# A change to a kernel

A Trainium2 kernel in Tile. Each change is traced through the code before it is run; then its result is given, and at the end why.

## The inputs

From the reference program:

~~~python
D_MODEL = 1024
BATCH = 1
SEQ = 256
DEPTH = 2
GRID_W = 64
CTX_LEN = 256
EPS = 1e-6
ROPE_BASE = 10000.0
Q_BLOCK = 128
F32 = jnp.float32
ML_HEADS = 4
ML_DH = 64
ML_W = ML_HEADS * ML_DH
ML_CHUNK = 128
ML_COLS = 4 * ML_W + 4 * ML_HEADS
MLA_HEADS = 4
MLA_Q_RANK = 192
MLA_KV_RANK = 128
MLA_NOPE = 64
MLA_ROPE = 32
MLA_V = 64
MLA_W = MLA_HEADS * MLA_V
MLA_COLS = MLA_Q_RANK + MLA_KV_RANK + MLA_ROPE
SW_HEADS = 4
SW_KV_HEADS = 2
SW_DH = 64
SW_WINDOW = 128
SW_BLOCK = 128
SW_W = SW_HEADS * SW_DH
SW_COLS = (SW_HEADS + 2 * SW_KV_HEADS) * SW_DH
LRU_W = 256
LRU_BLOCKS = 4
LRU_BW = LRU_W // LRU_BLOCKS
LRU_CONV = 4
LRU_C = 8.0
LRU_COLS = 2 * LRU_W
D_IN = ML_COLS + MLA_COLS + SW_COLS + LRU_COLS
D_MIX = ML_W + MLA_W + SW_W + LRU_W
COL_SPLITS = (ML_COLS, ML_COLS + MLA_COLS, ML_COLS + MLA_COLS + SW_COLS)
D_FF = 2816
N_EXPERTS = 8
TOP_K = 2
D_FF_EXPERT = 3584
kernel_name = 'hybrid_mlstm_mla_swa_rglru_moe_dit'
~~~

The reference program's inputs, by name, type and shape:

~~~text
x: float32 [1, 256, 1024]
c: float32 [1, 1024]
ctx: float32 [1, 256, 1024]
c_ctx: float32 [1024]
ada_w: float32 [2, 1024, 6144]
ada_b: float32 [2, 6144]
norm_mix: float32 [2, 1024]
norm_ffn: float32 [2, 1024]
w_in: float32 [2, 1024, 2416]
w_out: float32 [2, 1024, 1024]
ml_gate_b: float32 [2, 16]
ml_out_norm: float32 [2, 256]
mla_q_norm: float32 [2, 192]
mla_w_uq: float32 [2, 192, 384]
mla_kv_norm: float32 [2, 128]
mla_w_ukv: float32 [2, 128, 512]
mla_q_gain: float32 [2, 96]
mla_k_gain: float32 [2, 96]
sw_q_gain: float32 [2, 64]
sw_k_gain: float32 [2, 64]
sw_sink: float32 [2, 4]
lru_conv_w: float32 [2, 4, 256]
lru_conv_b: float32 [2, 256]
lru_wa: float32 [2, 2, 4, 64, 64]
lru_ba: float32 [2, 2, 256]
lru_wx: float32 [2, 2, 4, 64, 64]
lru_bx: float32 [2, 2, 256]
lru_lam: float32 [2, 2, 256]
ffn_w13: float32 [1, 1024, 5632]
ffn_w2: float32 [1, 2816, 1024]
moe_router: float32 [1, 1024, 8]
moe_router_b: float32 [1, 8]
moe_w13: float32 [1, 8, 1024, 7168]
moe_w2: float32 [1, 8, 3584, 1024]
~~~

## The kernel

This version passes the check below. Parts that the changes do not touch are left out, as marked.

~~~python
from contextlib import ExitStack, contextmanager
from itertools import chain
import numpy as np
import concourse.bass as bass
import concourse.tile as tile
from concourse import mybir
F32 = mybir.dt.float32
F32R = mybir.dt.float32r
I32 = mybir.dt.int32
AF = mybir.ActivationFunctionType
OP = mybir.AluOpType
AX = mybir.AxisListType
PSUM = bass.MemoryType.PSUM
D = 1024
KD = 8
NT = 512
CT, LT = slice(0, 256), slice(256, 512)
SEGS = (CT, LT)
EPS = 1e-6
D_FF = 2816
FE = 3584
NE = 8
FIRST = 0
SLOTS = {7: (128,), 0: (128, 32), 1: (128,), 2: (64,), 3: (64,), 4: (64,), 5: (64,), 6: (32,)}
BEYOND = ((0, 160, 128), (1, 128, 128), (2, 64, 128), (3, 64, 64), (4, 64, 64), (5, 64, 64), (6, 32, 64), (7, 128, 128))
CONST_COLS = {
# ... lines 27 to 31 left out
OFF, SPAN = {}, {}
# ... lines 33 to 39 left out
NCONST = _o
def shape_constants():
    c = np.zeros((128, NCONST), np.float32)
    def put(name, a):
        _, _, o, w = OFF[name]
        c[:a.shape[0], o:o + w] = a
# ... lines 46 to 55 left out
    def rope(dim):
        nf = dim // 4
        fr = (np.float32(10000.0) ** (-np.arange(nf, dtype=np.float32) / np.float32(nf))).astype(np.float32)
        cs = np.ones((4, 128, dim), np.float32)
        sn = np.zeros((4, 128, dim), np.float32)
        for h, q in enumerate((rows, cols)):
            a = q.astype(np.float32)[:, None] * fr[None, :]
            co, si = np.cos(a), np.sin(a)
            o = h * dim // 2
            cs[2:, :, o:o + dim // 2] = np.concatenate([co, co], 1).reshape(2, 128, -1)
            sn[2:, :, o:o + dim // 2] = np.concatenate([-si, si], 1).reshape(2, 128, -1)
        return [x.transpose(1, 0, 2).reshape(128, -1) for x in (cs, sn)]
# ... lines 68 to 71 left out
    put("fold", np.tile(np.eye(32), (4, 1)))
# ... lines 73 to 79 left out
    put("iota", np.tile(np.arange(320), (128, 1)))
    put("idx8", np.tile(np.arange(8), (128, 1)))
    put("rev8", np.tile(8 - np.arange(8), (128, 1)))
    put("tri8", np.tile((np.arange(8)[None, :] < np.arange(8)[:, None]).reshape(1, 64), (128, 1)))
    return c
def overlap(gens, n):
    live = []
    gens = list(gens)
    i = 0
    while gens or live:
        if gens and i % n == 0:
            live.append(gens.pop(0))
        i += 1
        for g in list(live):
            if next(g, live) is live:
                live.remove(g)
        yield
class Parts:
    def __init__(self, tiles, n):
        self.tiles, self.n = tiles, n
    def run(self, k, n):
        return self.tiles[k // self.n][:, k % self.n:k % self.n + n]
    def __getitem__(self, ix):
        _, k, *rest = ix
        return self.tiles[k // self.n][(slice(None), k % self.n, *rest)]
class Net:
    def __init__(self, tc, I, out, dbg=None, stage=99):
        self.tc, self.nc, self.I, self.out, self.dbg, self.stage = tc, tc.nc, I, out, dbg or {}, stage
        self.es = ExitStack()
        self.cp = self.es.enter_context(tc.tile_pool(name="const", bufs=1))
        self.cst = {}
        self.bg, self.aside = [], set()
        self.n = self.nload = self.phase = 0
        self.spare = None
    @contextmanager
    def psum(self, name, **tags):
        with self.tc.tile_pool(name=name, bufs=1, space=PSUM) as self.ps:
            self.banks = tags
            yield
    def dump(self, name, ap, rows=None):
        if name in self.dbg:
            dst = self.dbg[name]
            self.nc.sync.dma_start(dst, ap)
    def C(self, name):
        g, o, _, w = OFF[name]
        return self.cst[g][:, o:o + w]
    def load_consts(self, group, mk):
        a, b = SPAN[group]
        self.cst[group] = mk("c_" + group, (128, b - a))
        (self.nc.scalar if group == "base" else self.nc.sync).dma_start(self.cst[group], self.I["consts"][:, a:b])
    def bank(self, tag="A"):
        self.n += 1
        if tag not in self.banks:
            tag = next(iter(self.banks))
        return self.ps.tile([128, 512], F32, name=f"bank{tag}{self.n}", tag=tag, bufs=self.banks[tag])
    def load_w(self, shape, name, *parts):
        _, K, W = shape
        n = min(K, self.load // W)
        rs = []
        for k in range(0, K, n):
# ... lines 140 to 143 left out
            else:
                r = self.wp.tile([128, m, W], F32, name=name, tag="raw", bufs=self.nraw)
# ... lines 146 to 149 left out
    def split_w(self, raw, shape, name):
        _, K, W = shape
        n = min(K, self.piece // W)
        his, los = [], []
        with self.tc.high_priority(offset=self.ahead):
            for k in range(0, K, n):
                hi = self.wp.tile([128, n, W], F32R, name=name + "h", tag="whi", bufs=self.nhl)
                lo = self.wp.tile([128, n, W], F32R, name=name + "l", tag="wlo", bufs=self.nhl)
# ... lines 158 to 176 left out
    def weights(self, shape, name, src):
        with self.tc.high_priority(offset=self.ahead):
            r = self.load_w(shape, name, (slice(None), src))
        return self.split_w(r, shape, name)
    def setup(self):
        nc, cp, I = self.nc, self.cp, self.I
        p0 = self.T2("p0", shape=(16, 128))
        p1 = self.T2("p1", shape=(128, 128))
        rr = lambda a: a.rearrange("(r p) -> r p", p=128)
        q = nc.scalar
        q.dma_start(p0[0:8], I["c"].rearrange("o (r p) -> (o r) p", p=128))
        q.dma_start(p0[8:16], rr(I["c_ctx"]))
        self.load_consts("base", lambda n, s: cp.tile(list(s), F32, name=n))
# ... lines 190 to 197 left out
        sl = self.sl = self.cp.tile([128, 16], F32, name="sl")
        self.stat = self.mp.tile([128, 8, 32], F32, name="stat")
# ... lines 200 to 208 left out
        self.pc1 = cp.tile([128, 128], F32, name="pc1")
# ... lines 210 to 212 left out
        self.mod = [cp.tile([128, 48, 2], F32, name=f"mod{l}") for l in range(2)]
        self.amod = {}
    def params(self):
        nc, cp, I = self.nc, self.cp, self.I
# ... lines 217 to 230 left out
        self.pc2 = cp.tile([128, 128], F32, name="pc2")
        self.rowp = cp.tile([128, 2, 196], F32, name="rowp")
        o = 0
        for n, a, w in (("sw_q_gain", 0, 64), ("sw_k_gain", 0, 64), ("mla_q_gain", 64, 32), ("mla_k_gain", 64, 32),
                        ("sw_sink", 0, 4)):
            s = I[n][:, a:a + w]
            g.dma_start(self.rowp[:, :, o:o + w],
                        bass.AP(tensor=s.tensor, offset=s.offset, ap=[[0, 128], [s.shape[1] if a == 0 and w in (64, 4) else 96, 2], [1, w]]))
            o += w
        yield
# ... lines 241 to 244 left out
    def load_x(self):
        nc, cp = self.nc, self.cp
        xs = [cp.tile([128, 4, NT], F32, name=f"xT{k}") for k in range(2)]
        self.xT, self.dead = [xs[k // 4][:, k % 4] for k in range(KD)], xs[1]
        self.ssq = cp.tile([128, NT], F32, name="ssq")
        srcs = [self.I["ctx"], self.I["x"]]
        raws = []
        for t in range(4):
            raws.append(self.T6(f"xin{t}", (128, D)))
            with self.tc.high_priority(offset=4000):
                nc.sync.dma_start(raws[t], srcs[t // 2][0, (t % 2) * 128:(t % 2 + 1) * 128])
        self.tsq = cp.tile([128, 4], F32, name="tsq")
        part = cp.tile([128, 4, 2], F32, name="tsqp")
# ... lines 258 to 269 left out
    def ada(self, l, g, mk, tag="C", lag=3, aside=True):
# ... lines 271 to 273 left out
        def own(eng):
            return self.tc.issue_after(self.anchor(eng)) if aside else ExitStack()
        def mark(ins):
            if aside:
                self.aside.add(ins.ins.name)
        def load(k):
            r = rs[k] = mk("adaw", (128, 1024))
            with own(nc.sync) if aside else self.tc.high_priority(offset=2000):
                mark(nc.sync.dma_start(r, src[:, k]))
        for k in range(8 + lag):
# ... lines 284 to 360 left out
    def beside(self, gen, rate):
        self.bg.append([gen, rate if isinstance(rate, tuple) else (rate, rate), 0.0])
    def anchor(self, eng):
        for i in reversed(self.nc.cur_bb.bb.instructions):
            if i.engine == eng.engine and i.name not in self.aside:
                return i
    def tick(self, n=1.0):
        self.made = self.anchor(self.nc.vector)
        for q in list(self.bg):
            q[2] += q[1][self.phase] * n
            while q[2] >= 1:
                q[2] -= 1
                if next(q[0], self) is self:
                    self.bg.remove(q)
                    break
    def finish(self):
        for q in self.bg:
            for _ in q[0]:
                pass
        self.bg = []
    def scale_mod(self, l, which, ns=2, ks=slice(0, 8)):
        if (l, which) not in self.amod:
            self.amod[l, which] = self.cp.tile([128, 8, 2], F32, name=f"am{l}{which}")
        a = self.amod[l, which][:, ks, 0:ns]
        o, g = 8 + 24 * which, l * 64 + 8 * which
        g = self.pc1[:, g:g + 8][:, ks].unsqueeze(2).to_broadcast([128, ks.stop - ks.start, ns])
        self.nc.vector.scalar_tensor_tensor(a, self.mod[l][:, o:o + 8, 0:ns][:, ks], 1.0, g, op0=OP.add, op1=OP.mult)
# ... lines 388 to 403 left out
    def split_h(self, k, h, mk):
        nc = self.nc
        hi, lo = mk(f"hh{k}", F32R), mk(f"hl{k}", F32R)
        nc.scalar.activation(hi, h, AF.Copy)
        nc.vector.tensor_tensor(lo, h, hi.bitcast(F32), op=OP.subtract)
        self.hh.append(hi)
        self.hl.append(lo)
# ... lines 411 to 442 left out
    def first_h(self, mk):
# ... lines 444 to 446 left out
        def modulated(u):
            self.scale_mod(0, 0, ks=slice(4 * u, 4 * u + 4))
            for k in range(4 * u, 4 * u + 4):
                for s in range(2):
                    v, a, b = xn[k][:, SEGS[s]], self.amod[0, 0][:, k, 1 - s:2 - s], self.mod[0][:, k, 1 - s:2 - s]
                    if s:
                        nc.scalar.activation(v, v, AF.Identity, scale=a, bias=b)
                    else:
                        nc.vector.tensor_scalar(v, v, a, b, op0=OP.mult, op1=OP.add)
                self.split_h(k, xn[k], mk)
        raw = lambda n, sh: self.T4(n, sh) if n == "adaw" else self.T2(n, shape=sh)
        scale, shift = (self.ada(0, g, raw, tag, 0, False) for g, tag in ((1, "C"), (0, "A")))
        for _ in range(8):
# ... lines 460 to 471 left out
    def square_x(self, k, c0=0):
        nc = self.nc
        if k == 0:
            nc.scalar.activation(self.ssq[:, c0:], self.xT[k][:, c0:], AF.Square)
            return
        sq = self.wp.tile([128, NT], F32, name="sqx", tag="sqx", bufs=1)
        if k == 7:
            self.sq7 = sq
        for c in SEGS:
            if c.start >= c0:
                nc.scalar.activation(sq[:, c], self.xT[k][:, c], AF.Square)
        if k < 7:
            nc.vector.tensor_tensor(self.ssq[:, c0:], self.ssq[:, c0:], sq[:, c0:], op=OP.add)
    def mm3(self, out, whi, wlo, hhi, hlo, start, stop):
        t = self.nc.tensor
        t.matmul(out, lhsT=whi, rhs=hhi, start=start, stop=False)
        t.matmul(out, lhsT=whi, rhs=hlo, start=False, stop=False)
        t.matmul(out, lhsT=wlo, rhs=hhi, start=False, stop=stop)
    N4, N6 = 5, 4
    def T2(self, name, dt=F32, shape=(128, NT)):
        return self.mp.tile(list(shape), dt, name=name, tag="t2", bufs=self.N2)
    def T4(self, name, shape):
        return self.mp.tile(list(shape), F32, name=name, tag="t4", bufs=self.N4)
    def T6(self, name, shape):
        return self.mp.tile(list(shape), F32, name=name, tag="t6", bufs=self.N6)
    def win_unit(self, l, segs, name):
        W = sum(w for _, _, w in segs)
        with self.tc.high_priority(offset=self.ahead):
            r = self.load_w([128, 8, W], name,
                            *[(slice(o, o + w),
                               self.I["w_in"][l, :, c:c + w].rearrange("(k p) c -> p k c", p=128)) for o, c, w in segs])
        return self.split_w(r, [128, 8, W], name)
    def proj_T(self, w, a, b, c0=0):
        hi, lo = w
        bk = self.bank()
        for k in range(KD):
            self.mm3(bk[0:b - a, c0:], hi[:, k, a:b], lo[:, k, a:b], self.hh[k][:, c0:], self.hl[k][:, c0:],
                     k == 0, k == KD - 1)
        self.tick()
        return bk
    def proj_T2(self, w):
        hi, lo = w
        bs = [self.bank() for _ in range(2)]
        for k in range(KD):
            for c, b in enumerate(bs):
                s = slice(c * 128, c * 128 + 128)
                t, x, y = self.nc.tensor, self.hh[k], self.hl[k]
                t.matmul(b, lhsT=hi[:, k, s], rhs=x, start=(k == 0), stop=False)
                t.matmul(b, lhsT=lo[:, k, s], rhs=x, start=False, stop=False)
                t.matmul(b, lhsT=hi[:, k, s], rhs=y, start=False, stop=(k == KD - 1))
        self.tick(2)
        return bs
    def proj_N(self, w, t, W):
        hi, lo = w
        bk = self.bank()
        T = self.nc.tensor
        s = slice(t * 128, (t + 1) * 128)
        for k in range(KD):
            T.matmul(bk[:, :W], lhsT=self.hh[k][:, s], rhs=hi[:, k, :], start=(k == 0), stop=False)
            T.matmul(bk[:, :W], lhsT=self.hh[k][:, s], rhs=lo[:, k, :], start=False, stop=False)
            T.matmul(bk[:, :W], lhsT=self.hl[k][:, s], rhs=hi[:, k, :], start=False, stop=(k == KD - 1))
        self.tick(0.5)
        return bk
    def emit_y(self, i, y, c0):
        nc = self.nc
        hi, lo = (self.yp(f"y{p}{i}", F32R, (128, NT - c0)) for p in "hl")
        nc.scalar.activation(hi, y[:, c0:], AF.Copy)
        nc.vector.tensor_tensor(lo, y[:, c0:], hi.bitcast(F32), op=OP.subtract)
        self.yh[i], self.yl[i] = hi, lo
    def rstd(self, out, ss, dim):
        V = self.nc.vector
        n = ss.shape[-1]
        x, u = (self.mp.tile([128, n], F32, name=f"nw{i}", tag=f"nw{i}", bufs=2) for i in range(2))
        yi = self.mp.tile([128, n], I32, name="nwi", tag="nwi", bufs=2)
# ... lines 546 to 553 left out
    def tables(self, l):
        nc, mp = self.nc, self.mp
# ... lines 556 to 559 left out
        sw = mp.tile([128, 192], F32, name="gsw")
# ... lines 561 to 565 left out
        self.tab = mp.tile([128, 2, 4, 192], F32, name="tab")
# ... lines 567 to 570 left out
    def mlstm_gates(self, l, gs):
        nc, mp = self.nc, self.mp
# ... lines 573 to 579 left out
        V = nc.vector
# ... lines 581 to 585 left out
        def scan(dst, d0, d1, init, op0, op1):
            V.tensor_tensor_scan(dst[0:32], d0(0, None), d1(0, None), init, op0=op0, op1=op1)
            r = dst[32:64]
            V.tensor_tensor_scan(r[:, CT][:, ::-1], d0(1, CT), d1(1, CT), init, op0=op0, op1=op1)
            V.tensor_tensor_scan(r[:, LT][:, ::-1], d0(1, LT), d1(1, LT), r[:, 0:1], op0=op0, op1=op1)
        def view(t):
            return lambda d, s: t[0:32] if d == 0 else t[32:64, s][:, ::-1]
        ones = lambda d, s: self.C("ones")[32 * d:32 * d + 32, 0:1].to_broadcast([32, 512 if d == 0 else 256])
        scan(bb, ones, view(lf), 0.0, OP.mult, OP.add)
        V.tensor_tensor(av, bi[0:64], bb, op=OP.subtract)
# ... lines 596 to 602 left out
        self.acol = mp.tile([128, 4, 64], F32, name="acol")
        self.emcol = mp.tile([128, 4, 64], F32, name="emcol")
# ... lines 605 to 609 left out
    def mlstm_consts(self):
        nc, mp = self.nc, self.mp
        self.selr = mp.tile([64, 64], F32R, name="selr")
        self.identr = mp.tile([128, 128], F32R, name="identr")
        self.maskr = mp.tile([128, 2, 2, 128], F32R, name="maskr")
        with self.tc.issue_after(self.made):
            nc.vector.tensor_copy(self.selr, self.ident[0:64, 0:64])
            nc.vector.tensor_copy(self.identr, self.ident)
            for d in range(2):
                for i in range(2):
                    nc.vector.tensor_copy(self.maskr[:, d, i], self.C("mask_b" if d else "mask_f"))
    def mlstm(self, l, full):
        nc, mp = self.nc, self.mp
        V = nc.vector
# ... lines 624 to 639 left out
        def runs(d, s, ts):
            ts = list(ts)
            out = []
            for t in ts:
                if out and out[-1][1] == t:
                    out[-1][1] = t + 1
                else:
                    out.append([t, t + 1])
            return [(a, z, *place[d, s, a]) for a, z in out]
        def decays(h):
            E = Es[h] = [self.T2(f"E{i}") for i in range(len(rows))]
# ... lines 651 to 666 left out
        def products(h):
            E = Es[h]
# ... lines 669 to 679 left out
        def values(h):
            E = Es[h]
            for d in range(2):
# ... lines 683 to 692 left out
                den = mp.tile([128, nt], F32, name="den", tag="den", bufs=4)
# ... lines 694 to 699 left out
                else:
                    tmp = mp.tile([128, nt, 64], F32, name="htmp", tag="htmp", bufs=2)
# ... lines 702 to 721 left out
        ss = mp.tile([128, nt * 4], F32, name="hss")
# ... lines 723 to 735 left out
    def items(self, i0, full, heads, sink=None):
        return [dict(i0=i0, h=h, head=hd, t=t, w=256 if t < 2 else 512, sink=sink, last=t == 3)
                for h, hd in enumerate(heads) for t in ((0, 1, 2, 3) if full else (2, 3))]
    def attend(self, items, full):
        nc, mp = self.nc, self.mp
        V = nc.vector
        c0 = 0 if full else 256
        obs = {}
        def scores(q):
# ... lines 745 to 753 left out
            nm = mp.tile([128, 4], F32, name="nm", tag="nm", bufs=8)
# ... lines 755 to 761 left out
            P = q["P"] = self.T2("P")
# ... lines 763 to 768 left out
        def turn(q, i):
            w = q["w"]
            b = self.bank("A")
            for s in range(0, w, 128):
                nc.tensor.transpose(b[:, s:s + 128], q["P"][:, s:s + 128], self.ident)
            pt = q["PT"] = self.T2("PT")
            if i % 2:
                nc.scalar.activation(pt[:, :w], b[:, :w], AF.Copy)
            else:
                V.tensor_copy(pt[:, :w], b[:, :w])
        def value(q):
            i0, h, t, w = q["i0"], q["h"], q["t"], q["w"]
            c, p = h // 2, 64 * (h % 2)
            if (i0, c) not in obs:
                obs[i0, c] = self.bank("B")
            ob = obs[i0, c]
            for s in range(w // 128):
                nc.tensor.matmul(ob[p:p + 64, t * 128:(t + 1) * 128], lhsT=q["head"][2](s), rhs=q["PT"][:, s * 128:(s + 1) * 128],
                                 start=(s == 0), stop=(s == w // 128 - 1))
            if q["last"] and p:
                self.emit_y(i0 + c, ob, c0)
# ... lines 790 to 798 left out
    def rope(self, dst, x, parts, t0, nf, tmp):
        nc = self.nc
        nt, nh, w = x.shape[1:]
        pr = lambda a: a.rearrange("p t h (a s f) -> p (t h a) s f", s=2, f=nf)
        nc.scalar.activation(pr(tmp), pr(x)[:, :, ::-1, :], AF.Copy)
        for a, z, o in parts:
            tb = lambda i: self.tab[:, i, t0:t0 + nt, o:o + w].unsqueeze(2).to_broadcast([128, nt, z - a, w])
            nc.gpsimd.tensor_tensor(tmp[:, :, a:z], tmp[:, :, a:z], tb(1), op=OP.mult)
            nc.vector.tensor_tensor(x[:, :, a:z], x[:, :, a:z], tb(0), op=OP.mult)
        nc.vector.tensor_tensor(dst, x, tmp, op=OP.add)
    def mla(self, l, full):
        nc, mp = self.nc, self.mp
        V = nc.vector
# ... lines 812 to 817 left out
        Q = self.T6("Q", (128, nq, 4, 96))
        K = self.T6("K", (128, 4, 4, 96))
# ... lines 820 to 835 left out
        kr = mp.tile([128, 4, 1, 32], F32, name="kr")
        V.tensor_copy(kr.rearrange("p t h c -> p (t h c)"), bk[:, 0:128])
        n1, n2 = 16, nq * 4
        ss = mp.tile([128, n1 + 2 * n2 + 4], F32, name="mss")
# ... lines 840 to 851 left out
        sq = mp.tile([128, 4, 32], F32, name="krsq")
# ... lines 853 to 857 left out
        def bc(a, z, w):
            return ss[:, a:z].unsqueeze(2).to_broadcast([128, z - a, w])
# ... lines 860 to 866 left out
        self.rope(kr, kr, ((0, 1, 160),), 0, 8, mp.tile([128, 4, 1, 32], F32, name="krt"))
        nc.gpsimd.tensor_copy(K[:, :, :, 64:96], kr.to_broadcast([128, 4, 4, 32]))
        yield
        gq = mp.tile([96, 1], F32, name="gq")
        V.tensor_scalar(gq, self.pc2[0:96, 70 + l:71 + l], 96.0 ** -0.5, None, op0=OP.mult)
        heads = []
        for h in range(4):
# ... lines 874 to 882 left out
            nc.scalar.activation(kT, b[0:96], AF.Copy, scale=self.pc2[0:96, 72 + l:73 + l])
            heads.append((qT, kT, (lambda s, h=h: vm[:, s, h, :])))
        self.todo[2] = self.items(2, full, heads)
        yield
    def swa(self, l, full):
        nc, mp = self.nc, self.mp
        V = nc.vector
        t0 = 0 if full else 2
        X = self.swx
        Xv = X.rearrange("p t h c -> p (t h) c")
        ss = mp.tile([128, 24], F32, name="xss")
# ... lines 894 to 923 left out
        for kv in range(2):
            for g in range(2):
                heads.append((xt[g], xt[2 + kv], (lambda s, kv=kv: self.swv[:, s, kv, :])))
        self.todo[4] = self.items(4, full, heads, self.rowp[:, l, 192:196])
        yield
    def lru_params(self, l):
        nc, mp = self.nc, self.mp
# ... lines 931 to 938 left out
        if l == 0:
            lam = self.pc2[:, 52:60]
            t = mp.tile([128, 8], F32, name="lamt")
            self.nsp = self.cp.tile([128, 2, 8], F32, name="nsp")
# ... lines 943 to 950 left out
    def lru_gates(self, l):
        nc, mp = self.nc, self.mp
        V = nc.vector
        self.uc, self.sig = [], {}
        for c in range(2):
            u = self.uT[c].rearrange("p (s t) -> p s t", s=2)
            y = self.T2(f"uc{c}", shape=(128, 2, 256))
            cw = lambda j: self.pc2[:, 16 + l * 8 + j * 2 + c:17 + l * 8 + j * 2 + c]
            cb = self.pc2[:, 32 + 2 * l + c:33 + 2 * l + c]
            V.tensor_scalar(y, u, cw(2), cb, op0=OP.mult, op1=OP.add)
# ... lines 961 to 975 left out
    def lru_scan(self, l):
        nc, mp = self.nc, self.mp
        V = nc.vector
# ... lines 979 to 991 left out
        for c, d in cd:
# ... lines 993 to 997 left out
            else:
                rv = lambda x, s: x[:, s][:, ::-1]
                V.tensor_tensor_scan(rv(h, CT), rv(a, CT), rv(b, CT), 0.0, op0=OP.mult, op1=OP.add)
                V.tensor_tensor_scan(rv(h, LT), rv(a, LT), rv(b, LT), h[:, 0:1], op0=OP.mult, op1=OP.add)
# ... lines 1002 to 1005 left out
    def lru_out(self, full):
        nc = self.nc
        c0 = 0 if full else 256
        cs = slice(c0, NT)
        for c in range(2):
            h = self.hsc[c, 0]
            nc.vector.tensor_tensor(h[:, cs], self.gg[c][:, cs], h[:, cs], op=OP.mult)
    def mixer(self, l, full):
        nc, mp = self.nc, self.mp
        A = nc.scalar.activation
        V = nc.vector
# ... lines 1017 to 1019 left out
        T = self.T2
# ... lines 1021 to 1091 left out
        rs = self.mla_rs = mp.tile([128, 8], F32, name="mrs")
# ... lines 1093 to 1156 left out
            hi, lo = self.weights([128, k1 - k0, 256], "wo", src.rearrange("(k p) c -> p k c", p=128))
            for j in range(2):
                m = 2 * u + j
                if start:
                    bs[m] = self.bank()
                for k in range(k0, k1):
                    s = slice(j * 128, j * 128 + 128)
                    self.mm3(bs[m][:, q0:], hi[:, k - k0, s], lo[:, k - k0, s], self.yh[k], self.yl[k],
                             start and k == k0, stop and k == k1 - 1)
                if start:
                    self.tick()
                if stop:
                    for sg in ((0, 1) if full else (1,)):
                        c = SEGS[sg]
                        nc.vector.scalar_tensor_tensor(self.xT[m][:, c], bs[m][:, c], self.mod[l][:, 16 + m, 1 - sg:2 - sg],
                                                       self.xT[m][:, c], op0=OP.mult, op1=OP.add)
                    self.square_x(m, q0)
        for u in range(2):
            part(u, 2, 8, True, False)
        for u in range(2):
            part(u, 0, 2, False, True)
        for u in range(2, 4):
            part(u, 0, 8, True, True)
    def ffn(self, l, fp):
        nc = self.nc
        w13, w2 = self.I["ffn_w13"][0], self.I["ffn_w2"][0]
        for f0, nf in ((0, 8), (8, 8), (16, 6)):
            uh, ul = [], []
            for p in range(nf // 2):
                c = (f0 + 2 * p) * 128
                bs = []
                for o, n in ((0, "wa"), (D_FF, "wg")):
                    hi, lo = self.weights([128, 8, 256], n, w13[:, o + c:o + c + 256].rearrange("(k p) c -> p k c", p=128))
                    if not bs and f0 + p == 0:
                        bs = self.proj_T2((hi, lo))
                        continue
                    for j in range(2):
                        s = slice(j * 128, j * 128 + 128)
                        b = self.bank()
                        for k in range(KD):
                            self.mm3(b, hi[:, k, s], lo[:, k, s], self.hh[k], self.hl[k], k == 0, k == KD - 1)
                        bs.append(b)
                        self.tick()
                for j in range(2):
                    sg = fp.tile([128, NT], F32, name="sg", tag="sg", bufs=2)
                    nc.scalar.activation(sg, bs[2 + j], AF.Silu)
                    u = fp.tile([128, NT], F32, name="u", tag="u", bufs=2)
                    nc.vector.tensor_tensor(u, bs[j], sg, op=OP.mult)
                    hi = fp.tile([128, NT], F32R, name="uh", tag="uT", bufs=18)
                    lo = fp.tile([128, NT], F32R, name="ul", tag="uT", bufs=18)
                    nc.scalar.activation(hi, u, AF.Copy)
                    nc.vector.tensor_tensor(lo, u, hi.bitcast(F32), op=OP.subtract)
                    uh.append(hi)
                    ul.append(lo)
            for q in range(4):
                hi, lo = self.weights([128, nf, 256], "w2", w2[f0 * 128:(f0 + nf) * 128, q * 256:(q + 1) * 256]
                                      .rearrange("(k p) c -> p k c", p=128))
                for j in range(2):
                    m = 2 * q + j
                    s = slice(j * 128, j * 128 + 128)
                    b = self.bank()
                    for k in range(nf):
                        self.mm3(b, hi[:, k, s], lo[:, k, s], uh[k], ul[k], k == 0, k == nf - 1)
                    for sg in range(2):
                        c = SEGS[sg]
                        nc.vector.scalar_tensor_tensor(self.xT[m][:, c], b[:, c], self.mod[l][:, 40 + m, 1 - sg:2 - sg],
                                                       self.xT[m][:, c], op0=OP.mult, op1=OP.add)
                    if f0 == 16:
                        self.square_x(m)
                    self.tick(0.7)
    U2 = 21
    def S2(self, name, dt=F32, shape=(128, NT)):
        return self.mp.tile(list(shape), dt, name=name, tag="u2", bufs=self.U2)
    def sm(self, name, shape, dt=F32):
        return self.mp.tile(list(shape), dt, name=name)
    def router(self, mp):
        nc = self.nc
        mk = lambda n, sh, dt=F32: mp.tile(list(sh), dt, name=n)
        rt, self.rb, self.rw = mk("rt", (128, 8, 8)), mk("rb", (128, 8)), mk("rw", (128, 8, 16), F32R)
        s = self.I["moe_router_b"]
        nc.sync.dma_start(rt, self.I["moe_router"][0].rearrange("(k p) e -> p k e", p=128))
        nc.sync.dma_start(self.rb, bass.AP(tensor=s.tensor, offset=s.offset, ap=[[0, 128], [1, 8]]))
        self.load_consts("moe", mk)
        nc.scalar.activation(self.rw[:, :, 0:8], rt, AF.Copy)
        nc.vector.tensor_tensor(self.rw[:, :, 8:16], rt, self.rw[:, :, 0:8].bitcast(F32), op=OP.subtract)
    def route(self):
        nc = self.nc
        V = nc.vector
        lg = self.sm("lg", (128, 2, 8))
        rw, rb = self.rw, self.rb
        b = self.bank()
        for k in range(KD):
            nc.tensor.matmul(b[0:16, 0:256], lhsT=rw[:, k], rhs=self.hh[k], start=(k == 0), stop=False)
            nc.tensor.matmul(b[0:8, 0:256], lhsT=rw[:, k, 0:8], rhs=self.hl[k], start=False, stop=(k == KD - 1))
        lt = self.sm("lt", (16, 256))
        nc.scalar.activation(lt, b[0:16, 0:256], AF.Copy)
        b = self.bank()
        for t in range(2):
            nc.tensor.transpose(b[:, t * 16:t * 16 + 16], lt[:, t * 128:(t + 1) * 128], self.ident[0:16, 0:16])
        yield
        b8 = lambda a: a.unsqueeze(1).to_broadcast([128, 2, 8])
        c8 = lambda a: a.unsqueeze(2).to_broadcast([128, 2, 8])
        b = b[:, 0:32].rearrange("p (t i e) -> p t i e", i=2, e=8)
        V.tensor_tensor(lg, b[:, :, 0], b8(rb), op=OP.add)
        V.tensor_tensor(lg, b[:, :, 1], lg, op=OP.add)
        rev = self.C("rev8")
        m = self.sm("m12", (128, 2, 2))
        oh = [self.sm(f"oh{i}", (128, 2, 8)) for i in range(2)]
        tm, mx = self.sm("tm8", (128, 2, 8)), self.sm("mx", (128, 2))
        for i in range(2):
            V.tensor_reduce(m[:, i], lg, axis=AX.X, op=OP.max)
            V.tensor_tensor(tm, lg, c8(m[:, i]), op=OP.is_equal)
            V.tensor_tensor(tm, tm, b8(rev), op=OP.mult)
            V.tensor_reduce(mx, tm, axis=AX.X, op=OP.max)
            V.tensor_tensor(oh[i], b8(rev), c8(mx), op=OP.is_equal)
            if i == 0:
                V.scalar_tensor_tensor(lg, oh[0], -3.0e38, lg, op0=OP.mult, op1=OP.add)
        g = self.sm("g12", (128, 2, 2))
        V.tensor_tensor(g[:, 1], m[:, 1], m[:, 0], op=OP.subtract)
        nc.scalar.activation(g[:, 1], g[:, 1], AF.Exp)
        V.tensor_scalar(g[:, 0], g[:, 1], 1.0, None, op0=OP.add)
        V.reciprocal(g[:, 0], g[:, 0])
        V.tensor_tensor(g[:, 1], g[:, 1], g[:, 0], op=OP.mult)
        inf = self.inf = self.sm("inf", (128, 3, 2, 8))
        V.tensor_tensor(inf[:, 0], oh[0], oh[1], op=OP.add)
        yield
        b = self.bank()
        ones = self.C("ones")
        mk = inf[:, 0]
        for t in range(2):
            nc.tensor.matmul(b[:, 0:8], lhsT=ones, rhs=mk[:, t], start=(t == 0), stop=(t == 1))
        nc.tensor.matmul(b[:, 8:16], lhsT=self.C("utri"), rhs=mk[:, 0], start=True, stop=True)
        nc.tensor.matmul(b[:, 16:24], lhsT=ones, rhs=mk[:, 0], start=True, stop=False)
        nc.tensor.matmul(b[:, 16:24], lhsT=self.C("utri"), rhs=mk[:, 1], start=False, stop=True)
        cp = self.sm("cntpos", (128, 24))
        V.tensor_copy(cp, b[:, 0:24])
        cnt = cp[:, 0:8]
        key = self.sm("key", (128, 8))
        V.tensor_copy(inf[:, 1], cp[:, 8:24].rearrange("p (t e) -> p t e", e=8))
        yield
        V.tensor_copy(key, cnt)
        V.memset(key[:, FIRST:FIRST + 1], -1.0)
        V.tensor_tensor(inf[:, 2], oh[1], c8(g[:, 1]), op=OP.mult)
        V.tensor_tensor(oh[0], oh[0], c8(g[:, 0]), op=OP.mult)
        V.tensor_tensor(inf[:, 2], inf[:, 2], oh[0], op=OP.add)
        r1, r2 = self.sm("r1", (128, 8, 8)), self.sm("r2", (128, 8, 8))
        ce = key.unsqueeze(2).to_broadcast([128, 8, 8])
        cf = key.unsqueeze(1).to_broadcast([128, 8, 8])
        V.tensor_tensor(r1, cf, ce, op=OP.is_equal)
        V.tensor_tensor(r1, r1, self.C("tri8").rearrange("p (a b) -> p a b", b=8), op=OP.mult)
        V.tensor_tensor(r2, cf, ce, op=OP.is_gt)
        V.tensor_tensor(r1, r1, r2, op=OP.add)
        rank = self.sm("rank", (128, 8))
        V.tensor_reduce(rank, r1, axis=AX.X, op=OP.add)
        ix = self.C("idx8")
        ro = self.sm("ro", (128, 8, 8))
        V.tensor_tensor(ro, ix.unsqueeze(2).to_broadcast([128, 8, 8]), rank.unsqueeze(1).to_broadcast([128, 8, 8]),
                        op=OP.is_equal)
        pk = self.sm("pk", (128, 16))
        V.tensor_tensor(r1, ro, ix.unsqueeze(1).to_broadcast([128, 8, 8]), op=OP.mult)
        V.tensor_reduce(pk[:, 0:8], r1, axis=AX.X, op=OP.add)
        V.tensor_tensor(r1, ro, cnt.unsqueeze(1).to_broadcast([128, 8, 8]), op=OP.mult)
        V.tensor_reduce(pk[:, 8:16], r1, axis=AX.X, op=OP.add)
        for a, z, n in ((0, 1, 160.0), (1, 2, 128.0), (2, 6, 64.0), (6, 7, 32.0), (7, 8, 128.0)):
            V.tensor_scalar(pk[:, 8 + a:8 + z], pk[:, 8 + a:8 + z], n, None, op0=OP.is_gt)
        V.tensor_reduce(pk[:, 8:9], pk[:, 8:16], axis=AX.X, op=OP.max)
        pi = self.sm("pi", (128, 16), I32)
        V.tensor_copy(pi[:, 0:9], pk[:, 0:9])
        why = "an expert's number, 0 to 7 by construction"
        self.reg = [nc.values_load(pi[0:1, r:r + 1], engines=[mybir.EngineType.SP], min_val=0, max_val=NE - 1,
                                   skip_runtime_bounds_check_because=why) for r in range(NE - 1)]
        self.pi = pi
        self.inf = self.sm("infr", (128, 3, 2, 8))
        rr = self.sm("rr", (128, 2, 8, 8))
        for i in range(3):
            V.tensor_tensor(rr, inf[:, i].unsqueeze(2).to_broadcast([128, 2, 8, 8]),
                            ro.unsqueeze(1).to_broadcast([128, 2, 8, 8]), op=OP.mult)
            V.tensor_reduce(self.inf[:, i], rr, axis=AX.X, op=OP.add)
        yield
    def tokens(self):
        nc = self.nc
        self.ht = [[self.sm(f"ht{p}{t}", (128, D), F32R) for t in range(2)] for p in range(2)]
        for t in range(2):
            if t:
                yield
            c = slice(t * 128, t * 128 + 128)
            for p, src in enumerate((self.hh, self.hl)):
                for hf in range(2):
                    b = self.bank()
                    for k in range(4):
                        nc.tensor.transpose(b[:, k * 128:(k + 1) * 128], src[4 * hf + k][:, c].bitcast(F32), self.ident)
                    d = self.ht[p][t][:, hf * 512:(hf + 1) * 512]
                    nc.scalar.activation(d, b, AF.Copy)
        yield
        bs = []
        for t in range(2):
            c = slice(256 + t * 128, 384 + t * 128)
            for hf in range(2):
                b = self.bank()
                for k in range(4):
                    nc.tensor.transpose(b[:, k * 128:(k + 1) * 128], self.xT[4 * hf + k][:, c], self.ident)
                bs.append(b)
        self.acc = [self.xT[0:2], self.xT[2:4]]
        for i, b in enumerate(bs):
            nc.scalar.activation(self.acc[i // 2][i % 2], b, AF.Copy)
        yield
    def gather(self, blocks, col=None):
        res = []
        for _ in self.gathering(blocks, res, col):
            pass
        return res
    def gathering(self, blocks, res, col=None):
        nc = self.nc
        high = lambda: self.tc.high_priority(offset=600)
        W = sum(n for _, _, n in blocks)
        o = 0
        with high():
            G = self.mp.tile([128, 2, 256], F32R, name="G", tag="G", bufs=2)
            for r, base, n in blocks:
                q = r if col is None else col
                for t in range(2):
                    nc.vector.tensor_scalar(G[:, t, o:o + n], self.C("iota")[:, base:base + n], self.inf[:, 1, t, q:q + 1],
                                            self.inf[:, 0, t, q:q + 1], op0=OP.is_equal, op1=OP.mult)
                gt = self.mp.tile([128, 256], F32R, name="GT", tag="GT", bufs=5)
                b = self.bank()
                for t in range(2):
                    src = G[:, t, o:o + n].bitcast(F32)
                    if n < 128:
                        g2 = self.mp.tile([128, 128 // n, n], F32, name="g2", tag="g2", bufs=2)
                        nc.vector.tensor_copy(g2, src.unsqueeze(1).to_broadcast([128, 128 // n, n]))
                        src = g2.rearrange("p a b -> p (a b)")
                    nc.tensor.transpose(b[:, t * 128:(t + 1) * 128], src, self.ident)
                nc.scalar.activation(gt, b[:, 0:256], AF.Copy)
                x = self.mp.tile([128, 8, n], F32, name="xl", tag="xl", bufs=2) if n < 128 else \
                    self.mp.tile([128, 8, 2, 128], F32R, name="xe", tag="xe", bufs=1)
                res.append(dict(r=r, o=o, n=n, gt=gt, x=x))
                o += n
        yield
        for k in range(KD):
            with high():
                b = self.bank()
                bv = b.rearrange("p (i s) -> p i s", i=2)
                for i in range(2):
                    for t in range(2):
                        nc.tensor.matmul(bv[:, i, 0:W], lhsT=self.ht[i][t][:, k * 128:(k + 1) * 128], rhs=G[:, t, 0:W],
                                         start=(t == 0), stop=(t == 1))
                for i, q in enumerate(res):
                    src, dst = bv[:, :, q["o"]:q["o"] + q["n"]], q["x"][:, k]
                    if q["n"] < 128:
                        nc.scalar.activation(dst, src[:, 0], AF.Copy)
                        nc.vector.tensor_tensor(dst, dst, src[:, 1], op=OP.add)
                    elif k % 2:
                        nc.scalar.activation(dst, src, AF.Copy)
                    else:
                        nc.vector.tensor_copy(dst, src)
            if k % 2 and k < KD - 1:
                yield
    def which(self, r):
        return bass.ds(self.reg[r], 1) if r < NE - 1 else slice(FIRST, FIRST + 1)
    def products(self, bl, out, x, w, start, stop):
        t = self.nc.tensor
        n = bl["n"]
        if n == 128:
            hi, lo = w
            for j, b in enumerate(out):
                c = slice(512 * j, 512 * j + 512)
                t.matmul(b, lhsT=x[0], rhs=hi[:, c], start=start, stop=False)
                t.matmul(b, lhsT=x[0], rhs=lo[:, c], start=False, stop=False)
                t.matmul(b, lhsT=x[1], rhs=hi[:, c], start=False, stop=stop)
            return
        h = w.shape[-1] * n // 128
        for s in range(128 // n):
            t.matmul(out[0][n * s:n * s + n, 0:h], lhsT=x, rhs=w[:, s * h:(s + 1) * h], start=start, stop=stop)
    def tile_of(self, blocks, out, x, src, early, start, stop):
        _, K, W = src.shape
        if early is None:
            with self.tc.high_priority(offset=self.ahead):
                r = self.load_w([128, K, W], "w", (slice(None), src))
        else:
            r = early
        for bl in blocks:
            if bl["n"] < 128:
                for k in range(K):
                    self.products(bl, out[id(bl)], x(bl, k), r.tiles[0][:, k], start and k == 0, stop and k == K - 1)
        if any(bl["n"] == 128 for bl in blocks):
            hi, lo = self.split_w(r, [128, K, W], "w")
            for bl in blocks:
                if bl["n"] == 128:
                    for k in range(K):
                        self.products(bl, out[id(bl)], x(bl, k), (hi[:, k], lo[:, k]), start and k == 0, stop and k == K - 1)
    def turn(self, blocks, c, w):
        nc = self.nc
        for bl in blocks:
            n = bl["n"]
            for j, u in enumerate(bl.pop("t")):
                m = 4 if n == 128 else w * n // 128 // 128
                b = self.bank()
                for f in range(m):
                    nc.tensor.transpose(b[:, f * 128:(f + 1) * 128], u[:, f * 128:(f + 1) * 128], self.ident)
# ... lines 1456 to 1462 left out
                if "u" not in bl:
                    bl["u"] = self.mp.tile([128, 28, n], F32, name=f"ut{n}", tag=f"ut{n}", bufs=64 // n)
                dst = bl["u"][:, c // 128:(c + w) // 128].rearrange("p (s f) x -> p s f x", f=m)
                nc.scalar.activation(dst, bv.rearrange("p f (s x) -> p s f x", x=n), AF.Copy)
    def expert(self, blocks, last=False):
        nc = self.nc
        V = nc.vector
        r = blocks[0]["r"]
        e = self.which(r)
        w13, w2 = self.I["moe_w13"][0][e], self.I["moe_w2"][0][e]
        channels = lambda a: a.rearrange("o (k p) c -> p (o k) c", p=128)
        todo = None
        i = 0
        for c in range(0, FE, 1024):
# ... lines 1477 to 1479 left out
            for gate in (True, False):
                out = {id(bl): [self.bank() for _ in range(w // 512 if bl["n"] == 128 else 1)] for bl in blocks}
                for u in range(KD // n):
                    o = c + (FE if gate else 0)
                    early = self.early.pop(i, None) if r == NE - 1 else None
                    self.tile_of(blocks, out, lambda bl, k: (bl["x"][:, u * n + k, 0], bl["x"][:, u * n + k, 1]) if bl["n"] == 128
                                 else bl["x"][:, u * n + k], channels(w13[:, u * n * 128:(u + 1) * n * 128, o:o + w]), early,
                                 u == 0, u == KD // n - 1)
# ... lines 1488 to 1508 left out
        def inner(f):
            def x(bl, k):
                if bl["n"] == 128:
                    hi, lo = bl["u"][(f + k) // 4]
                    return hi[:, (f + k) % 4], lo[:, (f + k) % 4]
                return bl["u"][:, f + k]
            return x
# ... lines 1516 to 1527 left out
    def scale(self, blocks, out, last):
        nc = self.nc
        V = nc.vector
# ... lines 1531 to 1562 left out
    def blocks(self, r):
        return [(r, sum(SLOTS[r][:i]), n) for i, n in enumerate(SLOTS[r])]
# ... lines 1565 to 1623 left out
    def store(self):
        for c in range(2):
            for t in range(2):
                self.nc.sync.dma_start(self.out[t * 128:(t + 1) * 128, c * 512:(c + 1) * 512], self.acc[t][c])
    def halves(self):
        open_ = {}
        def mk(name, dt):
            kind = name.rstrip("01234567"), dt
            if kind in open_:
                return open_.pop(kind)[:, 256:512]
            t = self.S2(name, dt)
            open_[kind] = t
            return t[:, 0:256]
        return mk
    def elsewhere(self, i):
        ts = [self.S2("pre", F32, (128, 1, 512)) for _ in range(4)]
        o = (FE if i % 8 < 4 else 0) + i // 8 * 1024
        for q, t in enumerate(ts):
            k, c = i % 4 * 2 + q // 2, o + q % 2 * 512
            self.nc.sync.dma_start(t[:, 0], self.I["moe_w13"][0][FIRST, k * 128:(k + 1) * 128, c:c + 512])
        return ts
    def ffn_h(self, fp):
        return lambda n, dt: fp.tile([128, NT], dt, name=n, tag="t2", bufs=21)
    def run(self):
        tc, nc = self.tc, self.nc
        pool = tc.tile_pool
        self.nraw, self.nhl, self.load, self.piece, self.ahead = 3, 4, 1024, 512, 800
        right = dict(bufs=1, side="right")
        with pool(name="weights", **right) as self.wp:
            with pool(name="mix0", bufs=1) as self.mp, self.psum("pmix0", A=4, B=3, C=1):
# ... lines 1654 to 1656 left out
                self.g2row = self.cp.tile([128, D], F32, name="g2row")
                self.first_h(self.T2)
                with self.tc.issue_after(self.anchor(nc.sync)):
                    nc.sync.dma_start(self.g2row, bass.AP(tensor=s.tensor, offset=s.offset + 6 * D + 5 * D, ap=[[0, 128], [1, D]]))
                def mk(nm, sh):
                    return self.mp.tile(list(sh), F32, name=nm, tag=nm, bufs={"adaw": 4, "adar": 1}[nm])
# ... lines 1663 to 1669 left out
            with pool(name="ffn0", bufs=1) as fp, pool(name="ffn0s", bufs=1) as self.mp, self.psum("pffn", A=7, C=1):
                self.make_h(0, 1, self.ffn_h(fp))
                mk = lambda nm, sh=(128, NT): fp.tile(list(sh), F32, name=nm, tag=nm,
# ... lines 1673 to 1678 left out
            with pool(name="y1", **right) as yp, self.psum("pmix1", A=4, B=4):
                with pool(name="mix1", bufs=1) as self.mp:
                    self.N2, self.yp = 33, lambda n, dt, sh: yp.tile(list(sh), dt, name=n)
# ... lines 1682 to 1693 left out
def kernel(**inputs):
# ... lines 1695 to 1699 left out
    I = {k: nc.dram_tensor(f"in_{k}_dram", a.shape, mybir.dt.from_np(a.dtype), kind="ExternalInput").ap()
         for k, a in arrays.items()}
    out = nc.dram_tensor("out_0_dram", (256, D), F32, kind="ExternalOutput").ap()
# ... lines 1703 to 1707 left out
~~~

## The check

Each version is built for the chip and then run in the instruction-level simulator with its race detector on. The run must end, and the outputs must be finite and agree with the reference within bounds. A version can fail by a data race, a semaphore race, a deadlock, NaN or inf, wrong values, a read of memory that it has not written, or a refusal by the build. The simulator fills memory that was never written with NaN and refuses most reads of bytes that still belong to an earlier tile. Tile gives a tile its slot at its first write; tiles of one tag take their slots in the order in which the code first writes them, while other ready work may be reordered; a deadlock over slots is found when the kernel is built.

## Change 1, to the kernel above

~~~diff
--- before.py
+++ after.py
@@ -1224,7 +1224,7 @@
                     if f0 == 16:
                         self.square_x(m)
                     self.tick(0.7)
-    U2 = 21
+    U2 = 22
     def S2(self, name, dt=F32, shape=(128, NT)):
         return self.mp.tile(list(shape), dt, name=name, tag="u2", bufs=self.U2)
     def sm(self, name, shape, dt=F32):
@@ -1371,7 +1371,7 @@
         W = sum(n for _, _, n in blocks)
         o = 0
         with high():
-            G = self.mp.tile([128, 2, 256], F32R, name="G", tag="G", bufs=2)
+            G = self.mp.tile([128, 2, 192], F32R, name="G", tag="G", bufs=2)
             for r, base, n in blocks:
                 q = r if col is None else col
                 for t in range(2):
@@ -1382,7 +1382,7 @@
                 for t in range(2):
                     src = G[:, t, o:o + n].bitcast(F32)
                     if n < 128:
-                        g2 = self.mp.tile([128, 128 // n, n], F32, name="g2", tag="g2", bufs=2)
+                        g2 = self.mp.tile([128, 128 // n, n], F32, name="g2", tag="g2", bufs=1)
                         nc.vector.tensor_copy(g2, src.unsqueeze(1).to_broadcast([128, 128 // n, n]))
                         src = g2.rearrange("p a b -> p (a b)")
                     nc.tensor.transpose(b[:, t * 128:(t + 1) * 128], src, self.ident)
~~~

### Trace

1. Hunks in diff order.
   - `U2 = 21` becomes `U2 = 22`. Tag `u2` in the pool bound to `self.mp` gets one more slot for `S2` tiles.
   - `G` goes from `[128, 2, 256]` to `[128, 2, 192]` F32R, still tag `G`, `bufs=2`. Its indices are `G[:, t, o:o + n]` and `G[:, t, 0:W]`.
   - `g2` goes from `bufs=2` to `bufs=1`. It is written by VectorE and read by a TensorE transpose into bank `b`.

2. Space, hunk 1 against hunks 2 and 3. An `S2` tile of `(128, NT)` F32 holds 512 × 4 = 2048 bytes per partition, so `u2` grows by 2048. `G` falls from 2·256·4 = 2048 to 2·192·4 = 1536 bytes per slot, which saves 1024 over two slots. `g2` is `128 // n` × n = 128 floats = 512 bytes for n of 32 or 64, so one slot fewer saves 512. The net growth is 2048 − 1024 − 512 = 512 bytes per partition. The SBUF budget is about 208 KiB usable per partition, as the Trainium skill's SBUF page puts it. The pool list at the end of `run` is left out, so the total cannot be formed. The growth is small, but the headroom is unseen and stays a residual risk.

3. Hunk 1, lifetimes. Can an extra slot break an order? `halves` takes one `S2` tile for two names: the first call returns `t[:, 0:256]`, the second returns `open_.pop(kind)[:, 256:512]`. `elsewhere` takes four tiles by `for _ in range(4)`. Neither indexes a slot number, and `bufs=self.U2` is the only printed use of the constant. A tile waits for a slot only when all are occupied; with 22 the 22nd live tile no longer waits for a release, and the releases still precede any reuse. Within tag `u2`, the extra slot can only remove waits for a slot. That question closes on `tag="u2", bufs=self.U2`.

4. Hunk 2, width. Does any `o + n` or `W` pass 192? `W = sum(n for _, _, n in blocks)`. From `blocks(r)` with `SLOTS`:
   - r = 7: W = 128.
   - r = 0: n = 128 at o = 0, then n = 32 at o = 128, so the slice is `G[:, t, 128:160]` and W = 160.
   - r = 1: 128.
   - r = 2 to 5: 64.
   - r = 6: 32.

   The widest single-expert list is 160, below 192. Each `BEYOND` entry has n of 64 or 128, so one at a time is also inside.

5. Could several experts share one gather? `expert` reads `r = blocks[0]["r"]` and one weight slice `self.which(r)`, so its blocks belong to one expert. `lights` and `moe` are left out, so a combined list there cannot be read. The printed limits narrow it: `xe` has `bufs=1` and `xl` has `bufs=2`, so only one 128 block and two small ones can have buffers together. Two light experts give 128, and 128 plus one 64 gives 192 exactly. Only a list such as 128 + 32 + 64 = 224 would overrun, and no printed line builds it.

6. Hunk 2, written before read. With r = 0, the `tensor_scalar` loops write columns 0:128 and then 128:160 for t = 0 and t = 1. The matmul reads `rhs=G[:, t, 0:W]`, all of it written. Columns past W are never read. The row stride between t = 0 and t = 1 becomes 192 floats = 768 bytes, still element-aligned, and the output `bv[:, i, 0:W]` keeps its 256-column halves in one bank of 512 floats.

7. Hunk 3, one slot. For r = 0's second block (n = 32):
   - t = 0: `tensor_copy(g2, ...)` writes [128, 4, 32], then the transpose reads `src` into `b[:, 0:128]`.
   - t = 1: a new `g2` is first written, so it waits until the t = 0 transpose has released the slot.

   Can that wait form a cycle? The transpose needs `g2`, `self.ident` and bank `b`; `b` is requested before the `t` loop and is not waiting on the second `g2`. So the first transpose can run, the slot frees, and the second copy follows. Tile generates that wait itself, as an ordering of VectorE write after TensorE read.

8. Hunk 3, across blocks and generators. The next small block's `g2` waits for the previous block's t = 1 transpose, which was written earlier in the code and needs nothing from the later block. A bank for that earlier transpose is held already. No tile depends on a later `g2`, so one slot serialises the copies with the transposes without locking them.

9. Values. The bytes put into `G`, `g2`, `gt` and `x` are computed by unchanged instructions with unchanged operands, so the numbers stay as before the change.

10. Weighing. No fault appears in the printed lines. The riskiest new access is `G[:, t, 128:160]` for expert 0, closed by `SLOTS` giving `0: (128, 32)`. The remaining doubts are 512 bytes of unseen headroom and an unseen list wider than 192; either would end in a build refusal. The forecast is that the version passes.

Verdict before the run: it passes the check (chance of passing: 77 in 100).

### Result

The version passed the check. It also gave the right result on a Trainium2 chip.

## Why change 1 passed

A near version deadlocked:

~~~text
DeadlockException: Deadlock detected!
Tile G_12203 (needed by I-12204, InstTensorScalarPtr from kernel.py::1378) is waiting for a slot of tag 'G' (without tag= or offset=, a tile's tag is its name) of pool 'moe' (bufs=1); all of that tag's slots are held by G_12188.
If the tiles on a line above must be live at the same time, raise bufs= for their tag or give some of them another tag.
  line 1703, in kernel: with tile.TileContext(nc) as tc:
~~~

From that version to this one:

~~~diff
--- before.py
+++ after.py
@@ -1368,9 +1368,9 @@
     def gathering(self, blocks, res, col=None):
         nc = self.nc
-        high = lambda: self.tc.high_priority(offset=0)
+        high = lambda: self.tc.high_priority(offset=600)
         W = sum(n for _, _, n in blocks)
         o = 0
         with high():
-            G = self.mp.tile([128, 2, 256], F32R, name="G", tag="G", bufs=1)
+            G = self.mp.tile([128, 2, 192], F32R, name="G", tag="G", bufs=2)
             for r, base, n in blocks:
                 q = r if col is None else col
@@ -1383,5 +1383,5 @@
                     src = G[:, t, o:o + n].bitcast(F32)
                     if n < 128:
-                        g2 = self.mp.tile([128, 128 // n, n], F32, name="g2", tag="g2", bufs=2)
+                        g2 = self.mp.tile([128, 128 // n, n], F32, name="g2", tag="g2", bufs=1)
                         nc.vector.tensor_copy(g2, src.unsqueeze(1).to_broadcast([128, 128 // n, n]))
                         src = g2.rearrange("p a b -> p (a b)")
~~~

The nearest place to a break is slot lifetime in `gathering`. A `G` is held from its first `tensor_scalar` until the last of the eight `k` trips, because every trip's matmul reads `rhs=G[:, t, 0:W]` after the `yield`. The near version had `tag="G", bufs=1`. Its message says `G_12203`, needed by a tensor_scalar, waits while `G_12188` holds the only slot. The two names are 15 apart, so the second head likely follows the first before that tile's matmuls. Those matmuls likely need banks that come behind the second head's transpose bank in tag order, which closes the cycle; the message does not name that link, and the callers are left out.

The deciding rule is the message's: live tiles of one tag need that many slots. `bufs=2` on `G` supplies them here. The near version also had `offset=0`; offset 600 alone with one slot is not run.

The single `g2` slot survives because its tile ends at once: the transpose directly after the copy is its only reader, and that transpose's bank `b` is requested before the `t` loop. Width 192 holds the widest single-expert list of `SLOTS`, 128 + 32 = 160.

The trace in hindsight. Steps 7 and 8 decided the riskiest cut, the single `g2` slot, by showing that the transpose needs no later tile. Step 4 gave the width of the single-expert lists, 160 against 192. Step 5 rested on left-out `lights` and `moe`: the printed lines could not exclude a list of 224, and the pass settles that no gather in this run overran 192. The pass also settles step 2's open total: 2048 − 1024 − 512 = 512 bytes more did fit. The trace did not ask how many `G` tiles are live together, which is the near version's fault; the version under review keeps two slots.

To carry over. When a change cuts a tile's `bufs` inside a generator, find the tile's last reader: one read directly after its write can take one slot if that reader needs no later tile, while one read across `yield`s needs a slot for each tile of its tag that must be live at the same time.
